# A change to a kernel

A Trainium2 kernel in raw Bass. Each change is traced through the code before it is run; then its result is given, and at the end why.

## The inputs

From the reference program:

~~~python
D_MODEL = 1024
BATCH = 1
SEQ = 512
DEPTH = 2
HEAD_DIM = 64
N_HEADS_A = D_MODEL // (2 * HEAD_DIM)
N_KV_GROUPS = 2
HEADS_PER_GROUP = N_HEADS_A // N_KV_GROUPS
A_WIDTH = N_HEADS_A * HEAD_DIM
KV_WIDTH = N_KV_GROUPS * HEAD_DIM
ROPE_DIM = HEAD_DIM // 4
ROPE_THETA = 500000.0
CMP_BLOCK = 32
CMP_STRIDE = 16
CMP_HIDDEN = 2 * HEAD_DIM
SEL_BLOCK = 64
SEL_TOPK = 16
WINDOW = 512
Q_CHUNK = 128
N_BRANCH = 3
CONV_WIDTH = 3
B_WIDTH = D_MODEL - A_WIDTH
P_IN = A_WIDTH + 6 * KV_WIDTH + N_BRANCH * N_HEADS_A + 3 * B_WIDTH
POOL_WINDOWS = (2, 4, 8, 16)
POOL_GROUP = D_MODEL // len(POOL_WINDOWS)
D_FF = 2816
N_EVEN = (DEPTH + 1) // 2
N_ODD = DEPTH // 2
EPS = 1e-6
NEG = -1e30
kernel_name = 'hybrid_nsa_shortconv_pool_macaron'
_drawn_inputs = setup_inputs
def setup_inputs(seed: int = 0) -> dict:
    key = jax.random.key(seed)
    ks = jax.random.split(key, 20)
    f32 = jnp.float32
    def nrm(k, shape, fan_in):
        return jax.random.normal(k, shape, f32) * (fan_in ** -0.5)
    def gain(k, shape):
        return 1.0 + 0.02 * jax.random.normal(k, shape, f32)
    x = jax.random.normal(ks[0], (BATCH, SEQ, D_MODEL), f32)
    positions = jnp.broadcast_to(jnp.arange(SEQ, dtype=jnp.int32), (BATCH, SEQ))
    return {
        'x': x,
        'positions': positions,
        'ffn_norm': gain(ks[1], (DEPTH, 2, D_MODEL)),
        'ffn_w_gate': nrm(ks[2], (DEPTH, 2, D_MODEL, D_FF), D_MODEL),
        'ffn_w_up': nrm(ks[3], (DEPTH, 2, D_MODEL, D_FF), D_MODEL),
        'ffn_w_down': nrm(ks[4], (DEPTH, 2, D_FF, D_MODEL), D_FF),
        'mix_norm': gain(ks[5], (DEPTH, D_MODEL)),
        'hyb_w_in': nrm(ks[6], (N_EVEN, D_MODEL, P_IN), D_MODEL),
        'hyb_q_norm': gain(ks[7], (N_EVEN, HEAD_DIM)),
        'hyb_k_norm': gain(ks[8], (N_EVEN, N_BRANCH, HEAD_DIM)),
        'hyb_cmp_pos': 0.02 * jax.random.normal(ks[9], (N_EVEN, 2, CMP_BLOCK, HEAD_DIM), f32),
        'hyb_cmp_w1': nrm(ks[10], (N_EVEN, 2, CMP_BLOCK * HEAD_DIM, CMP_HIDDEN), CMP_BLOCK * HEAD_DIM),
        'hyb_cmp_w2': nrm(ks[11], (N_EVEN, 2, CMP_HIDDEN, HEAD_DIM), CMP_HIDDEN),
        'hyb_conv_w': nrm(ks[12], (N_EVEN, CONV_WIDTH, B_WIDTH), CONV_WIDTH),
        'hyb_w_out': nrm(ks[13], (N_EVEN, A_WIDTH + B_WIDTH, D_MODEL), A_WIDTH + B_WIDTH),
        'pool_w': nrm(ks[14], (N_ODD, len(POOL_WINDOWS), POOL_GROUP, POOL_GROUP), POOL_GROUP),
        'pool_scale': 0.5 + 0.05 * jax.random.normal(ks[15], (N_ODD, D_MODEL), f32),
    }
def setup_inputs(seed=0):
    import zlib
    import numpy as np
    out = dict(_drawn_inputs(seed))
    spreads = {}
    factors = {'ffn_norm': 3.444,
     'hyb_q_norm': 8.0,
     'hyb_k_norm': 8.0,
     'hyb_cmp_pos': 8.0,
     'pool_scale': 8.0}
    for name, (base, spread) in spreads.items():
        noise = np.random.default_rng([zlib.crc32(name.encode()), seed]).standard_normal(out[name].shape)
        drawn = base * np.exp(spread * noise) if base else spread * noise
        out[name] = jnp.asarray(drawn.astype(out[name].dtype))
    for name, factor in factors.items():
        out[name] = (out[name] * factor).astype(out[name].dtype)
    return out
~~~

## The kernel

This version passes the check below. Parts that the changes do not touch are left out, as marked.

~~~python
from contextlib import ExitStack
import numpy as np
import concourse.bass as bass
from concourse import mybir
F32 = mybir.dt.float32
F32R = mybir.dt.float32r
BF16 = mybir.dt.bfloat16
I32 = mybir.dt.int32
ALU = mybir.AluOpType
ACT = mybir.ActivationFunctionType
AX_X = mybir.AxisListType.X
P = 128
# ... lines 13 to 16 left out
KF = F // P
KH2 = KF // 2
DH = 64
# ... lines 20 to 22 left out
NCP = 32
# ... lines 24 to 31 left out
FIRST, LAST = 2, KF // 2 - 1
STEPS = LAST - FIRST + 1
FORMS = 7
HALVES = STEPS - 1
TAIL_TILES = KF - 2 * HALVES
H = T // 2
WP = KD * P
UNITS = 8 + FORMS * STEPS + 2 * HALVES + KD
U_FFN = {0: 0}
U_MIX = U_FFN[0] + UNITS
U_LOOP = U_MIX + 6
U_OUT = U_LOOP + 16
U_FFN[1] = U_OUT + KD
U_FFN[2] = U_FFN[1] + UNITS
U_TAIL = U_FFN[2] + UNITS - 2
U_GROUP = (U_TAIL + 1, U_TAIL + 3, U_TAIL + 4, U_TAIL + 5)
U_FFN[3] = U_TAIL + 6
U_END = U_FFN[3] + UNITS
BLOCKS = [KD] * U_END
DMAS = [1] * U_END
STARTS = (0, U_MIX, U_FFN[2], U_FFN[3])
SLOT = [(n - max(at for at in STARTS if at <= n)) % 4 for n in range(U_END)]
W_AT = [n % 3 * WP for n in range(U_END)]
def u_form(ffn, s, m):
    return U_FFN[ffn] + 8 + (FORMS + 2) * (s - FIRST) + m
def u_half(ffn, h, i):
    return u_form(ffn, FIRST + h, FORMS + i)
def u_last(ffn, d):
    return u_form(ffn, LAST, FORMS + d) + (ffn == 2 and d == KD - 1)
FORM_OF = {u_form(ffn, s, m): (ffn, s, m) for ffn in range(4) for s in range(FIRST, LAST + 1) for m in range(FORMS)}
HALF_OF = {u_half(ffn, h, i): (ffn, h, i) for ffn in range(4) for h in range(HALVES) for i in range(2)}
LAST_OF = {u_last(ffn, d): (ffn, d) for ffn in range(4) for d in range(KD)}
MADE_AS = {3: 1, 4: 2, 2: 3, 5: 4}
def step_landed_by(ffn, s):
# ... lines 66 to 72 stand in the diff
    return step_landed_by(ffn, LAST - 1 if d < 4 else LAST) + 32
for ffn in range(4):
    for j in range(UNITS + (4 if ffn == 2 else 0)):
        n = U_FFN[ffn] + j
        if j >= 8:
            DMAS[n] = 0
    for d in range(KD):
        BLOCKS[u_last(ffn, d)] = TAIL_TILES
for n in U_GROUP:
    BLOCKS[n] = 4
for u in range(4):
    DMAS[U_LOOP + 4 * u] = 2
for u in range(KD):
    DMAS[U_OUT + u] = 3
def landed_by(n):
    return 16 * sum(DMAS[m] for m in range(n + 1) if SLOT[m] == SLOT[n])
XG_OF = {version: version for version in range(6)}
WINDOWS = (2, 4, 8, 16)
BAND_AT = (0, 129, 260, 395)
N_BAND = 538
SUMS_OF = {1: 1, 2: 2, 3: 3, 5: 4}
COPY_ORDER = (0, 1, 4, 3, 2, 5, 6, 7)
FIRST_ORDER = (1, 0, 2, 3, 4, 5, 6, 7)
STATS = ["x0", "x1", "ks", "kw", "q0", "q1", "q2", "kc", "q3", "x2", "x3", "x4", "x5"]
AUX = ["gains", "rows", "t_vs", "t_vw", "t_gates", "t_hid", "w2", "rot_kc", "t_vc"]
LAST_P = 23
ROTATED = {"ks": (0, 1), "kw": (1, 1), "q0": (0, 2), "q3": (0, 5)}
OUT_PARTS = ((0, 2), (2, 4), (4, 6), (6, 7))
# ... lines 101 to 108 left out
def shape_constants():
    c = np.zeros((P, N_CONST + 2 * N_BAND), np.float32)
    r = np.arange(P)
    c[:, C_ID:C_ID + P] = np.eye(P)
# ... lines 113 to 121 left out
    c[:, C_MASK:C_MASK + P] = np.where(r[None, :] > r[:, None], NEG, 0.0)
    n = np.arange(NCP)
    for q in range(NQ):
        bad = (16 * n[None, :] + 31 > q * P + r[:, None]) | (n[None, :] >= NC)
        c[:, C_CMASK + q * NCP:C_CMASK + (q + 1) * NCP] = np.where(bad, NEG, 0.0)
    c[:, C_VALID] = r >= 31
    c[:, C_SEL:C_SEL + 24] = r[:, None] % 32 == np.arange(24)[None, :]
    for g, w in enumerate(WINDOWS):
        later = np.arange(P - 1 + w)[None, :] - r[:, None]
        inside = (later >= 0) & (later < w)
        counts = np.minimum(np.arange(P - 1 + w) + 1, w)[None, :]
        for at, many in ((0, w), (N_BAND, counts)):
            c[:, N_CONST + at + BAND_AT[g]:N_CONST + at + BAND_AT[g] + P - 1 + w] = inside / many - (later == 0)
    return c
def circle_parts():
    out, rest = [], 2 * np.pi
    for bits in (9, 20):
        part = np.floor(rest * 2.0 ** bits) / 2.0 ** bits
        out.append(float(part))
        rest -= part
    return out + [float(np.float32(rest))]
PI_PARTS = circle_parts()
ROUND = 1.5 * 2.0 ** 23
# ... lines 145 to 148 left out
def build(nc, A, out):
    with ExitStack() as ctx:
        def sb(name, shape, dt=F32, where=ctx):
            return where.enter_context(nc.sbuf_tensor(name, shape, dt))
        def sem(name):
            return ctx.enter_context(nc.semaphore(name))
# ... lines 155 to 179 left out
        ang, turns, step_ = sin_t[:, 0:T], cos_t[:, 0:T], raw[:, 3, KH2 * P - T:KH2 * P]
# ... lines 181 to 278 left out
        angle_ready = sem("angle_ready")
# ... lines 280 to 312 left out
        c_max_step = sem("c_max_step")
        c_shifted = sem("c_shifted")
        c_total_step = sem("c_total_step")
        c_exp_done = sem("c_exp_done")
        c_sum_step = sem("c_sum_step")
        c_scale_ready = sem("c_scale_ready")
        c_p_scaled = sem("c_p_scaled")
        c_pt_done = sem("c_pt_done")
        c_pt_ready = sem("c_pt_ready")
        pt_by_act = sem("pt_by_act")
        pt_by_dve = sem("pt_by_dve")
        pv_done = sem("pv_done")
        o_hi_ready = sem("o_hi_ready")
        o_lo_ready = sem("o_lo_ready")
        band_landed = sem("band_landed")
        z_done = sem("z_done")
        z_by_act = sem("z_by_act")
        z_by_dve = sem("z_by_dve")
        band_done = sem("band_done")
        out_turned = sem("out_turned")
        out_copied = sem("out_copied")
        out_stored = sem("out_stored")
        step_landed = [sem(f"step_landed{b}") for b in range(2)]
        half_landed = sem("half_landed")
        mix_landed = sem("mix_landed")
        x_scaled = sem("x_scaled")
        t_step = sem("t_step")
        t_made = sem("t_made")
# ... lines 341 to 347 stand in the diff
        pair_scaled = sem("pair_scaled")
        last_scaled = sem("last_scaled")
        pair_silu = sem("pair_silu")
        pair_product = sem("pair_product")
        turn_hi_ready = sem("turn_hi_ready")
        turn_lo_ready = sem("turn_lo_ready")
        part_added = sem("part_added")
        ident = consts[:, C_ID:C_ID + P]
        ones = consts[:, C_ONE:C_ONE + P]
        block_ones = consts[:, C_BLK:C_BLK + P]
        rot = consts[:, C_ROT:C_ROT + P]
        freq = consts[:, C_FREQ:C_FREQ + 1]
        select = consts[:, C_SEL:C_SEL + 24]
        raw_flat = raw[:, :, :].rearrange("p s w -> p (s w)")
        s1 = raw_flat[:, 4 * WP:5 * WP]
        raw_c = scratch[:, :, :].rearrange("p s w -> p (s w)")
        def weight(w, n, first, end):
            return w[:, W_AT[n] + first:W_AT[n] + end]
        def step_at(s):
            return raw_flat[:, 0:4 * WP] if (s - FIRST) % 2 else raw_b[:, :]
        def last_at(half):
            return step_at(LAST - 1 + half)[:, 0:TAIL_TILES * 4 * P]
        def quarter_row(s, a, kh):
            return step_at(s)[:, (2 * a + kh) * WP:(2 * a + kh + 1) * WP]
        def quarter(s, a, kh):
            return as_form(quarter_row(s, a, kh))
        def as_form(w):
            return w.rearrange("p (m k f) -> p m k f", m=2, f=P)
# ... lines 376 to 395 left out
        def q_of(ffn, s):
            return STEPS * ffn + s - FIRST
# ... lines 398 to 443 left out
        def _(sp):
# ... lines 445 to 448 left out
            def load(n, i, *parts):
                at_least(sp, lo_ready, n - 3 + 4 * i)
                for dst, src in parts:
                    sp.dma_start(dst, src).then_inc(raw_landed[SLOT[n]], 16)
# ... lines 453 to 494 left out
            def load_last(ffn, half):
                sp.wait_ge(lo_ready, u_form(ffn, LAST - 1 + half, 6) + 1)
                w = A["ffn_w_down"][ffn // 2, ffn % 2][:, half * 4 * P:(half + 1) * 4 * P]
                each = TAIL_TILES // 2
                for part_ in range(2):
                    f = 2 * HALVES + part_ * each
                    sp.dma_start(last_at(half)[:, part_ * each * 4 * P:(part_ + 1) * each * 4 * P].rearrange("p (k c) -> p k c", k=each),
                                 blocks_of(w[f * P:(f + each) * P, :])).then_inc(step_landed[(LAST - 1 + half - FIRST) % 2], 16)
            def load_forms(ffn):
# ... lines 504 to 507 left out
                for s in range(FIRST + 2, LAST + 1):
# ... lines 509 to 584 left out
        def _(pe):
# ... lines 586 to 590 left out
            def stat(index, weights, source, cols_=T):
                at_least(pe, ms_ready, index)
                mm(ps_stat[:, 0:cols_], weights, source, start=True, stop=True).then_inc(stat_done, 1)
# ... lines 594 to 765 left out
            def last_round(ffn, version_out):
# ... lines 767 to 774 left out
                pe.wait_ge(turn_lo_ready, q_of(ffn, LAST))
# ... lines 776 to 779 left out
                pe.wait_ge(turn_lo_ready, q_of(ffn, LAST) + 1)
# ... lines 781 to 797 left out
            def run_ffn(ffn, version, version_out):
                up(ffn, version, 0, True)
                up(ffn, version, 1, False)
                for s in range(FIRST, LAST + 1):
                    for m in range(FORMS):
                        form(ffn, s, m)
                    if s < LAST:
# ... lines 805 to 833 left out
            def turn_values(name, count, source):
                aux_start(name)
                pe.wait_ge(proj_scaled, count)
                for q in range(NQ):
                    t = nc.tensor.transpose(ps_aux[:, q * P:(q + 1) * P], source[:, q * P:(q + 1) * P], ident)
# ... lines 839 to 1057 left out
                    pe.wait_ge(x_ready, KD * 4 + KD)
                for k in range(2):
                    mix(2, b, k)
            pe.wait_ge(lo_ready, U_GROUP[3] + 1)
            pe.wait_ge(xg_lo_ready, KD * XG_OF[4] + 7)
            for b in range(NQ - 1):
                mix(3, b, 0)
            token_sums()
            pe.wait_ge(ms_ready, STATS.index("x4") + 1)
            mix(2, NQ - 1, 0)
            mix(2, NQ - 1, 1).then_inc(unit_done, 1)
            mix(3, NQ - 1, 0)
            pe.wait_ge(xg_lo_ready, KD * XG_OF[4] + 8)
            for b in range(NQ):
                mix(3, b, 1).then_inc(z_done if b < NQ - 1 else unit_done, 1)
            pe.wait_ge(band_landed, 16 * 3)
            for d in range(KD):
                band_product(d)
            run_ffn(3, 5, 6)
        @block.scalar
        def _(act):
            def copy(dst, src):
                return nc.scalar.copy(dst, src)
            def split(n, i=0):
                n += 4 * i
                at_least(act, unit_done, n - 2)
                if n in FORM_OF:
                    ffn, s, m = FORM_OF[n]
# ... lines 1086 to 1092 stand in the diff
                    act.wait_ge(half_landed, half_landed_by(*HALF_OF[n][:2]))
                elif n in LAST_OF:
                    ffn, d = LAST_OF[n]
                    act.wait_ge(step_landed[(LAST - 1 + d // 4 - FIRST) % 2], last_landed_by(ffn, d))
                elif n in U_GROUP:
                    act.wait_ge(mix_landed, 16 * 4)
                else:
                    act.wait_ge(raw_landed[SLOT[n]], landed_by(n))
                source, shaped = split_shapes(n)
                copy(shaped(weight(w_hi, n, 0, BLOCKS[n] * P)), source).then_inc(hi_ready, 1)
            def negate(ffn, s):
                act.wait_ge(step_landed[(s - FIRST) % 2], step_landed_by(ffn, s))
                a21 = quarter_row(s, 1, 0)
                nc.scalar.activation(a21, a21, ACT.Copy, scale=-1.0).then_inc(negated, 1)
                act.wait_ge(lo_ready, u_form(ffn, s - 1, 3) + 1)
# ... lines 1108 to 1114 stand in the diff
                                     scale=cols[:, bass.ds(gain + d, 1)]).then_inc(xg_hi_ready, 1)
            def take_x(version, d, gain, odd=None):
                at_least(act, ss_step, KD * version + d - 1)
                act.wait_ge(x_ready, KD * version + d + 1)
                if gain is not None:
                    xg_high(d, gain)
                nc.scalar.activation(square_of(d % 2 if odd is None else odd), tile_of(x_t, d),
                                     ACT.Square).then_inc(sq_ready, 1)
            def sums_high(version):
                act.wait_ge(ss_step, KD * (version + 1))
                copy(ss_parts[:, 0, :], ss[:, :]).then_inc(ss_hi_ready, 1)
            def root(name, width, cols_=T, i=0):
                index = STATS.index(name) + i
                act.wait_ge(stat_done, index + 1)
                at_least(act, root_ready, index)
                query = name[0] == "q"
                nc.scalar.activation(ms[:, 0:cols_], ps_stat[:, 0:cols_], ACT.Sqrt, scale=1.0 if query else 1.0 / width,
                                     bias=eps_q_col if query else eps_col[:, :]).then_inc(ms_ready, 1)
            def scale_x(ffn, c, gain):
                x = x_t[:, :].rearrange("p (h k c) -> p h k c", h=2, k=4)
                for h in range(2):
                    for k in range(2):
                        at = gain + 4 * h + 2 * c + k
                        last = nc.scalar.activation(scaled_x(c)[:, h, k, :], x[:, h, 2 * c + k, :], ACT.Copy,
                                                    scale=cols[:, at:at + 1])
                last.then_inc(x_scaled, 1)
            def x_forms_high(ffn, c):
                act.wait_ge(t_made, 2 * ffn + c + 1)
                copy(quarters_of_x(xt_hi)[:, :, 2 * c:2 * c + 2, :], differences(c)).then_inc(xt_hi_ready, 1)
            def first_pairs(ffn):
                n, f = U_FFN[ffn], 4 * ffn
                def silu(u):
                    act.wait_ge(gate_scaled, f + u + 1)
                    nc.scalar.activation(work[:, u % 2, :], work[:, u % 2, :], ACT.Silu).then_inc(silu_ready, 1)
                def high(u):
                    act.wait_ge(a_ready, f + u + 1)
                    copy(tile_of(turn_hi, u), work[:, u % 2, :]).then_inc(act_hi_ready, 1)
                if ffn in (0, 3):
                    if ffn == 3:
                        silu(0)
                    x_forms_high(ffn, 0)
                    if ffn == 0:
                        silu(0)
                    else:
                        split(n + 6)
                    x_forms_high(ffn, 1)
                    if ffn == 0:
                        split(n + 5)
                        split(n + 6)
                    high(0)
# ... lines 1165 to 1170 stand in the diff
                    split(n + 5)
                    silu(0)
                    high(0)
                    split(n + 6)
# ... lines 1175 to 1186 stand in the diff
            def pair_of_silu(q):
                act.wait_ge(last_scaled, q + 1)
                nc.scalar.activation(pair_gu[:, 0, :, :], pair_gu[:, 0, :, :], ACT.Silu).then_inc(pair_silu, 1)
            def pair_high(ffn, s):
                at = turn_at(2 * s)
                act.wait_ge(pair_product, q_of(ffn, s) + 1)
                copy(turn_hi[:, at:at + 2 * T], work[:, :, :].rearrange("p a t -> p (a t)")).then_inc(turn_hi_ready, 1)
            def snapshot(ffn, s, m, dst):
                act.wait_ge(unit_done, u_form(ffn, s, m) + 1)
                copy(dst, ps_s[:, s % 2 + 2 * (m == 3), :].rearrange("p (m c) -> p m c", m=2)).then_inc(snapped, 1)
            def step(ffn, s):
                q, n = q_of(ffn, s), u_form(ffn, s, 0)
                if s > FIRST:
                    split(n + 2)
                if s == FIRST:
                    act.wait_ge(xt_lo_ready, 2 * ffn + 2)
                else:
                    act.wait_ge(pair_product, q)
                snapshot(ffn, s, 0, pair_gu[:, :, 0, H:T])
                if s == FIRST:
# ... lines 1207 to 1218 stand in the diff
                    split(n + 9)
                    pair_of_silu(q)
                    pair_high(ffn, s)
                    split(n + 10)
                if ffn == 0 and s == LAST - 2:
                    rope_tables()
                    nc.scalar.preload_act_table(ACT.Silu)
            def last_round(ffn, version_out, gain):
                pair_of_silu(q_of(ffn, LAST))
                split(u_last(ffn, 2))
                pair_high(ffn, LAST)
                for d in range(KD if ffn != 2 else KD - 2):
                    if d < KD - 1 and u_last(ffn, d) + 3 < U_END:
                        split(u_last(ffn, d) + 3)
                    if ffn < 3:
                        take_x(version_out, d, gain, d % 2)
            def square_tokens(h, q):
                act.wait_ge(x_landed[NQ * h + q], 16)
                at = NQ * h + q
                nc.scalar.activation(squared_tokens[at], x_in[:, q, h * T:(h + 1) * T], ACT.Square,
                                     accum_out=sums_t[:, at:at + 1]).then_inc(token_sq, 1)
            def first_high(d):
                if d == 0:
                    act.wait_ge(x_ready, 1)
                else:
                    act.wait_ge(x_turned, d + 1)
                nc.scalar.activation(tile_of(xg_hi, d), turned_banks[d] if d else tile_of(x_t, 0), ACT.Copy,
                                     scale=cols[:, R_FFN + d:R_FFN + d + 1]).then_inc(xg_hi_ready, 1)
# ... lines 1247 to 1251 left out
            def run_ffn(ffn, version, version_out, gain):
# ... lines 1253 to 1275 left out
                for s in range(FIRST, LAST + 1):
                    step(ffn, s)
                last_round(ffn, version_out, gain)
            def rope_tables():
# ... lines 1280 to 1284 left out
                nc.scalar.activation(turns, ang, ACT.Abs).then_inc(trig_ready, 1)
                nc.scalar.activation(sin_t[:, 0:T], ang, ACT.Sin).then_inc(trig_ready, 1)
                act.wait_ge(trig_ready, 2)
                nc.scalar.activation(cos_t[:, 0:T], turns, ACT.Sin, scale=-1.0,
# ... lines 1289 to 1305 left out
            def square(name, dst, src, i=0):
                act.wait_ge(stat_done, STATS.index(name) + i)
                nc.scalar.activation(dst, src, ACT.Square).then_inc(head_sq, 1)
# ... lines 1309 to 1322 left out
            def fetch_partner(name, i=0):
                slot_ = ROTATED[name][0]
                act.wait_ge(gained, head_tiles(name) + i)
                for g in range(2):
                    for low, high in ((0, 8), (8, 0)):
                        act.dma_start(partner[g * DH + low:g * DH + low + 8, slot_, :],
                                      work[g * DH + high:g * DH + high + 8, slot_, :]).then_inc(partner_landed[slot_], 16)
# ... lines 1330 to 1483 left out
        def _(dve):
            tt = nc.vector.tensor_tensor
            stt = nc.vector.scalar_tensor_tensor
            ts = nc.vector.tensor_scalar
            steps = [0]
            def then(ins):
                steps[0] += 1
                ins.then_inc(dve_step, 1)
                dve.wait_ge(dve_step, steps[0])
            def split(n, i=0):
                n += 4 * i
                dve.wait_ge(hi_ready, n + 1)
                source, shaped = split_shapes(n)
                tt(shaped(weight(w_lo, n, 0, BLOCKS[n] * P)), source, shaped(f32(weight(w_hi, n, 0, BLOCKS[n] * P))),
                   ALU.subtract).then_inc(lo_ready, 1)
            def sums_low(version):
                dve.wait_ge(ss_hi_ready, SUMS_OF[version])
                tt(ss_parts[:, 1, :], ss[:, :], f32(ss_parts[:, 0, :]), ALU.subtract).then_inc(ss_lo_ready, 1)
            def invert(name, dst, cols_=T, i=0):
# ... lines 1503 to 1505 left out
                nc.vector.reciprocal(dst, ms[:, 0:cols_]).then_inc(root_ready, 1)
            def xg_low(version, d, gain):
                dve.wait_ge(xg_hi_ready, KD * XG_OF[version] + d + 1)
                stt(tile_of(xg_lo, d), tile_of(x_t, d), cols[:, bass.ds(gain + d, 1)], f32(tile_of(xg_hi, d)),
                    ALU.mult, ALU.subtract).then_inc(xg_lo_ready, 1)
# ... lines 1511 to 1514 left out
            def x_forms(ffn, c):
# ... lines 1516 to 1521 left out
                tt(t[:, 0, :, :], b11, b12, ALU.subtract).then_inc(t_step, 1)
                tt(t[:, 2, :, :], b22, b12, ALU.subtract)
                dve.wait_ge(t_step, 2 * i + 1)
                stt(t[:, 1, :, :], t[:, 0, :, :], -1.0, b22, ALU.mult, ALU.subtract).then_inc(t_step, 1)
                dve.wait_ge(t_step, 2 * i + 2)
                tt(t[:, 3, :, :], b21, t[:, 1, :, :], ALU.add).then_inc(t_made, 1)
            def x_forms_low(ffn, c):
                dve.wait_ge(xt_hi_ready, 2 * ffn + c + 1)
                tt(quarters_of_x(xt_lo)[:, :, 2 * c:2 * c + 2, :], differences(c), f32(quarters_of_x(xt_hi)[:, :, 2 * c:2 * c + 2, :]),
                   ALU.subtract).then_inc(xt_lo_ready, 1)
            def sum_1(ffn):
                dve.wait_ge(step_landed[0], step_landed_by(ffn, FIRST))
                dve.wait_ge(lo_ready, U_FFN[ffn] + 8)
                stt(s1, quarter_row(FIRST, 1, 0), -1.0, quarter_row(FIRST, 1, 1), ALU.mult, ALU.subtract).then_inc(s_made, 1)
            def sum_3(ffn):
                dve.wait_ge(s_made, 4 * ffn + 1)
                a21 = quarter_row(FIRST, 1, 0)
                tt(a21, quarter_row(FIRST, 0, 0), a21, ALU.subtract).then_inc(s_made, 1)
            def sum_2(ffn):
# ... lines 1541 to 1543 left out
                tt(a11, a11, s1, ALU.add).then_inc(s_made, 1)
            def sum_4(ffn):
# ... lines 1546 to 1548 left out
                tt(a12, a12, quarter_row(FIRST, 0, 0), ALU.add).then_inc(s_made, 1)
            def first_pairs(ffn, version):
# ... lines 1551 to 1565 left out
                def low_of(u):
                    dve.wait_ge(act_hi_ready, f + u + 1)
                    tt(tile_of(turn_lo, u), work[:, u % 2, :], f32(tile_of(turn_hi, u)), ALU.subtract).then_inc(act_lo_ready, 1)
# ... lines 1569 to 1585 left out
                    invert("x5", rstd[:, :])
                    gate_of(0)
                    up_of(0)
                    x_forms(ffn, 0)
                    split(n + 5)
                    x_forms(ffn, 1)
                else:
                    sums_low(version)
                    split(n + 2)
                    x_forms(ffn, 0)
                    split(n + 3)
                    x_forms(ffn, 1)
                    invert(f"x{version}", rstd[:, :])
                    split(n + 4)
                    gate_of(0)
                    up_of(0)
                    split(n + 5)
                product_of(0)
                if ffn == 0:
                    positions()
                    angles()
                if ffn in (0, 3):
                    split(n + 6)
                    gate_of(1)
                    x_forms_low(ffn, 0)
                    up_of(1)
                    low_of(0)
                    product_of(1)
# ... lines 1614 to 1632 stand in the diff
                    gate_of(1)
                    up_of(1)
                    split(n + 6)
                    product_of(1)
                    x_forms_low(ffn, 1)
                    low_of(1)
                    split(n + 7)
                    gate_of(2)
                    sum_1(ffn)
                    sum_3(ffn)
                    up_of(2)
                    split(n + 8)
                    product_of(2)
                    sum_2(ffn)
                    low_of(2)
                    gate_of(3)
                    split(n + 9)
                    sum_4(ffn)
                    up_of(3)
                    split(n + 10)
                product_of(3)
                low_of(3)
            def in_halves(ap):
                return ap.rearrange("p (m c) -> p m c", m=2)
            def rstd_of(first, *shape):
                ap = rstd[:, first:first + H]
                for _ in shape:
                    ap = ap.unsqueeze(1)
                return ap.to_broadcast([P, *shape, H])
            def add_to(ffn, s, m, dst):
                dve.wait_ge(unit_done, u_form(ffn, s, m) + 1)
                dve.wait_ge(snapped, 3 * q_of(ffn, s) + {1: 1, 4: 3, 5: 2}[m])
                tt(dst, in_halves(ps_s[:, s % 2 + 2 * (m != 4), :]), dst, ALU.add).then_inc(added, 1)
# ... lines 1666 to 1673 left out
            def pair_low(ffn, s):
                at = turn_at(2 * s)
                dve.wait_ge(turn_hi_ready, q_of(ffn, s) + 1)
                tt(turn_lo[:, at:at + 2 * T], work[:, :, :].rearrange("p a t -> p (a t)"), f32(turn_hi[:, at:at + 2 * T]),
                   ALU.subtract).then_inc(turn_lo_ready, 1)
            def add_half(ffn, h, i):
# ... lines 1680 to 1683 left out
                for e in range(2):
                    x = tile_of(x_t, h % 2 * 4 + 2 * i + e)
                    stt(x, half_bank(2 * i + e), 0.5, x, ALU.mult, ALU.add).then_inc(part_added, 1)
            def step(ffn, s):
# ... lines 1688 to 1707 left out
                if s < LAST:
# ... lines 1709 to 1713 left out
            def last_round(ffn, version_out, gain):
                product(q_of(ffn, LAST))
                split(u_last(ffn, 2))
                pair_low(ffn, LAST)
# ... lines 1718 to 1729 left out
            def add_last(ffn, d):
# ... lines 1731 to 1733 left out
                for h in range(parts):
                    each = T // parts
                    x = x_t[:, d * T + h * each:d * T + (h + 1) * each]
                    stt(x, ps_y[:, d % 2, h * each:(h + 1) * each], 0.5, x, ALU.mult, ALU.add).then_inc(x_ready, 1)
# ... lines 1738 to 1744 left out
            def first_low(d):
                dve.wait_ge(xg_hi_ready, FIRST_ORDER.index(d) + 1)
                stt(tile_of(xg_lo, d), turned_banks[d] if d else tile_of(x_t, 0), cols[:, R_FFN + d:R_FFN + d + 1], f32(tile_of(xg_hi, d)),
                    ALU.mult, ALU.subtract).then_inc(xg_lo_ready, 1)
            def first_rstd():
# ... lines 1750 to 1752 left out
                tt(root_t, sums_t[:, 0:NQ], sums_t[:, NQ:2 * NQ], ALU.add).then_inc(ss_step, KD)
# ... lines 1754 to 1756 left out
                for q in range(NQ):
                    last = ts(work2[:, q * P:(q + 1) * P], ident, rstd_t[:, q:q + 1], None, ALU.mult)
# ... lines 1759 to 1762 left out
            def angles():
# ... lines 1764 to 1767 left out
                ts(ang, pos_f[:, :], freq, None, ALU.mult).then_inc(angle_ready, 1)
                dve.wait_ge(angle_ready, 1)
            def sum_squares():
                dve.wait_ge(sq_ready, KD * 5)
                then(tt(sq_tiles[:, 0:4, :], sq_tiles[:, 0:4, :], sq_tiles[:, 4:8, :], ALU.add))
                split(U_FFN[3] + 2)
                then(tt(sq_tiles[:, 0:2, :], sq_tiles[:, 0:2, :], sq_tiles[:, 2:4, :], ALU.add))
                tt(ss[:, :], sq_tiles[:, 0, :], sq_tiles[:, 1, :], ALU.add).then_inc(ss_step, KD)
            def run_ffn(ffn, version, version_out, gain):
                first_pairs(ffn, version)
                for s in range(FIRST, LAST + 1):
# ... lines 1779 to 1783 left out
            then(nc.vector.memset(half[:, :], float(np.pi / 2)))
# ... lines 1785 to 1796 left out
            def scaled(n, p, dst, src_rows=slice(0, P), i=0):
                dve.wait_ge(unit_done, n + 1 + 4 * i)
                bank = ps_y[:, 0, :] if p == LAST_P else ps_s[:, p % 4, :]
                tt(dst, bank[src_rows, :], rstd[src_rows, :], ALU.mult).then_inc(proj_scaled, 1)
            def gain_and_norm(name, gain, dst, cols_=T, i=0):
                dve.wait_ge(root_ready, STATS.index(name) + 1 + i)
                stt(dst, dst, cols[:, gain:gain + 1], ss[:, 0:cols_], ALU.mult, ALU.mult).then_inc(gained, 1)
            def rope(name, dst, i=0):
                slot_, count = ROTATED[name]
                turn_ = head_tiles(name) - (name == "q3")
                dve.wait_ge(partner_landed[slot_], 64 * count + 64 * i)
                dve.wait_ge(m1_ready, head_tiles(name) + i)
                tt(dst, partner[:, slot_, :], sin_t[:, 0:T], ALU.mult).then_inc(rope_step, 1)
                dve.wait_ge(rope_step, turn_ + i)
                tt(dst, dst, m1[:, :], ALU.add).then_inc(rope_ready, 1)
# ... lines 1812 to 1818 left out
            def gelu_argument():
# ... lines 1820 to 1823 left out
                then(tt(arg, x, x, ALU.mult))
                then(ts(arg, arg, 0.044715, 1.0, ALU.mult, ALU.add))
                tt(arg, arg, x, ALU.mult).then_inc(gelu_in, 1)
            def gelu_result():
                x, arg = hid[:, 0, :], hid[:, 1, :]
                dve.wait_ge(gelu_tanh, 1)
                then(stt(arg, arg, 1.0, x, ALU.add, ALU.mult))
                ts(x, arg, 0.5, None, ALU.mult).then_inc(hid_ready, 1)
# ... lines 1832 to 1860 left out
            ts(gates_in, gate[:, 0, :], 1.0, None, ALU.add).then_inc(aux_free, 1)
            dve.wait_ge(aux_free, AUX.index("t_gates") + 1)
            then(nc.vector.reciprocal(gates_in, gates_in))
            cmp_gates = gate[:, 1, 0:24].rearrange("p (h b) -> p h b", b=3)[:, :, 0]
            then(ts(cmp_gates, cmp_gates, consts[:, C_VALID:C_VALID + 1], None, ALU.mult))
            def project_four(b, i, extra=None):
# ... lines 1867 to 1871 left out
                for u in range(4):
# ... lines 1873 to 1883 left out
                    if u == 2:
# ... lines 1885 to 1890 left out
                        ts(y, v, conv_w(2), None, ALU.mult).then_inc(conv_step, 1)
                        dve.wait_ge(conv_step, 4 * b + 2 + 4 * i)
                        stt(y[:, 1:T], v[:, 0:T - 1], conv_w(1), y[:, 1:T], ALU.mult, ALU.add).then_inc(conv_step, 1)
                        dve.wait_ge(conv_step, 4 * b + 3 + 4 * i)
                        stt(y[:, 2:T], v[:, 0:T - 2], conv_w(0), y[:, 2:T], ALU.mult, ALU.add).then_inc(conv_step, 1)
# ... lines 1896 to 1914 left out
            def convolved_low(j, at):
                dve.wait_ge(ob_hi_ready, j + 1)
                tt(tile_of(ob_lo, j), at, f32(tile_of(ob_hi, j)), ALU.subtract).then_inc(ob_lo_ready, 1)
# ... lines 1918 to 1926 left out
            def kc_rope():
# ... lines 1928 to 1930 left out
                for g in range(2):
                    part = slice(g * NCP, (g + 1) * NCP)
                    s_at = sin_t[:, :].rearrange("p (n e) -> p n e", e=16)[:, 1:NCP + 1, 15]
                    last = tt(kc[:, part], ps_aux[:, part], s_at, ALU.mult)
# ... lines 1935 to 1940 left out
                for g in range(2):
                    rows_, part = slice(g * DH, (g + 1) * DH), slice(g * NCP, (g + 1) * NCP)
                    last = tt(keys_c[rows_, part], kc[rows_, part], kcm[rows_, 1, part], ALU.add)
                last.then_inc(rope_ready, 1)
            def maxima(j, s):
# ... lines 1946 to 1949 left out
                nc.vector.reduce_max(m[:, 0:2], ps_s[:, 2 * (s % 2):2 * (s % 2) + 2, 0:width], AX_X,
                                     negate=True).then_inc(negmax_ready, 1)
            def maxima_c(j):
# ... lines 1953 to 1955 left out
                tt(probs_c, scores_of_c, small_c[:, 4, :].unsqueeze(2).to_broadcast([P, 2 * NQ, NCP]),
                   ALU.subtract).then_inc(c_shifted, 1)
# ... lines 1958 to 1965 left out
            def scales(j, s):
# ... lines 1967 to 1972 left out
                ts(p, p, m[:, 4:5], gate[:, 1, at:at + 1], ALU.mult, ALU.mult).then_inc(scale_ready, 1)
# ... lines 1974 to 1979 left out
            def output_low(j, half_of):
                dve.wait_ge(o_hi_ready, 2 * j + half_of + 1)
                at = j * T + half_of * 2 * P
                tt(o_lo[:, at:at + 2 * P], ps_aux[:, half_of * 2 * P:(half_of + 1) * 2 * P], f32(o_hi[:, at:at + 2 * P]),
                   ALU.subtract).then_inc(o_lo_ready, 1)
# ... lines 1985 to 2013 left out
            for d in range(KD):
                split(U_OUT + d + 2)
                dve.wait_ge(unit_done, U_OUT + d + 1)
                tt(tile_of(x_t, d), ps_s[:, 2 + d % 2, :], tile_of(x_t, d), ALU.add).then_inc(x_ready, 1)
# ... lines 2018 to 2020 left out
            def scale_tokens(half, b):
                ts(z_t[:, b, half * T:(half + 1) * T], z_banks[half][b], rstd_t[:, b:b + 1], None,
                   ALU.mult).then_inc(z_by_dve, 1)
            def add_pooled(d):
                dve.wait_ge(band_done, d + 1)
                stt(tile_of(x_t, d), band_banks[d], cols[:, R_PSC + d:R_PSC + d + 1], tile_of(x_t, d), ALU.mult,
                    ALU.add).then_inc(x_ready, 1)
# ... lines 2028 to 2035 left out
            tt(ss[:, :], ss[:, :], square_of(KD - 1), ALU.add).then_inc(token_total, 1)
# ... lines 2037 to 2052 left out
            split(U_FFN[3] + 1)
            for d in range(3, KD):
                add_pooled(d)
                xg_low(5, d - 1, R_FFN + 24)
            xg_low(5, KD - 1, R_FFN + 24)
            run_ffn(3, 5, 6, None)
            end_low()
        @block.gpsimd
        def _(pool):
            tt = nc.gpsimd.tensor_tensor
            ts = nc.gpsimd.tensor_scalar
            steps = [0]
            def then(ins):
                steps[0] += 1
                ins.then_inc(pool_step, 1)
                pool.wait_ge(pool_step, steps[0])
            def sums(version, tiles=KD):
                for d in range(tiles):
                    pool.wait_ge(sq_ready, KD * (version - 1) + d + 1)
                    if d == 0:
                        at_least(pool, stat_done, STATS.index(f"x{version}"))
                        nc.gpsimd.tensor_copy(ss[:, :], square_of(d)).then_inc(ss_step, 1)
                    else:
                        pool.wait_ge(ss_step, KD * version + d)
                        tt(ss[:, :], ss[:, :], square_of(d), ALU.add).then_inc(ss_step, KD - d if d == tiles - 1 else 1)
            def cosine(name, slot_, i=0):
                pool.wait_ge(gained, head_tiles(name) + i)
                at_least(pool, rope_ready, head_tiles(name) - 1 + i)
# ... lines 2081 to 2113 stand in the diff
            nc.gpsimd.memset(ptc[:, :], 0.0)
            nc.gpsimd.memset(keys_c[:, :], 0.0)
            nc.gpsimd.memset(partner[:, :, :], 0.0)
            then(nc.gpsimd.memset(gate_w[:, :, :], 0.0))
            nc.gpsimd.memset(prob[:, :, :].rearrange("p c (g t) -> p c g t", g=2)[:, :, :, T - 1:TE], 0.0).then_inc(mix_zeroed, 1)
            pool.wait_ge(gate_w_landed, 16)
            tt(gate_w[:, :, 0:24], gate_raw[:, :, :], cols[:, R_MIX:R_MIX + KD].unsqueeze(2).to_broadcast([P, KD, 24]),
               ALU.mult).then_inc(gate_w_ready, 1)
            pool.wait_ge(trig_ready, 3)
            def blocks(c):
                pool.wait_ge(proj_scaled, 3 + c)
                pool.wait_ge(odd_ready, c + 1)
                e = prob[:, c, :].rearrange("p (g m b e) -> p g b m e", g=2, b=8, e=2)
                dst = qf[:, c * 2 * T:(c + 1) * 2 * T].rearrange("p (j g n) -> p g j n", g=2, n=NCP)
                for g in range(2):
                    for a in range(2):
                        at = R_POS + 16 * c + 8 * a
                        tt(dst[:, g, 8 * a:8 * a + 8, :], e[:, g, :, a:a + NCP, 0],
                           cols[:, at:at + 8].unsqueeze(2).to_broadcast([P, 8, NCP]), ALU.add).then_inc(blk_step, 1)
            cosine("ks", 0)
            blocks(0)
            blocks(1)
            cosine("kw", 1)
            with pool.Fori(0, 3) as i:
                cosine("q0", 0, i)
            pool.wait_ge(gained, head_tiles("kc"))
            for g in range(2):
                part = slice(g * NCP, (g + 1) * NCP)
                c_at = cos_t[:, :].rearrange("p (n e) -> p n e", e=16)[:, 1:NCP + 1, 15]
                last = tt(kcm[:, 1, part], kcv[:, 0, part], c_at, ALU.mult)
            last.then_inc(m1_ready, 1)
            cosine("q3", 0)
            def scale_second(j, s):
# ... lines 2147 to 2149 left out
                ts(p, p, small[:, s % 2, 5:6], gate[:, 1, j * 3 + c * 24 + 13 + of:j * 3 + c * 24 + 14 + of], ALU.mult,
# ... lines 2151 to 2155 left out
            def split_low(n):
                pool.wait_ge(hi_ready, n + 1)
                tt(weight(w_lo, n, 0, KD * P), raw[:, SLOT[n], 0:KD * P], f32(weight(w_hi, n, 0, KD * P)),
                   ALU.subtract).then_inc(lo_ready, 1)
# ... lines 2160 to 2166 left out
            def all_form_sums(ffn):
                for s in range(FIRST + 1, LAST + 1):
                    form_sums(ffn, s)
# ... lines 2170 to 2177 left out
def kernel(**inputs):
# ... lines 2179 to 2182 left out
    for name in _INS + ["consts"]:
        a = shape_constants() if name == "consts" else np.ascontiguousarray(inputs[name])
# ... lines 2185 to 2189 left out
~~~

## The check

Each version is built for the chip and then run in the instruction-level simulator with its race detector on. The run must end, and the outputs must be finite and agree with the reference within bounds. A version can fail by a data race, a semaphore race, a deadlock, NaN or inf, wrong values, a read of memory that it has not written, or a refusal by the build. The simulator fills memory that was never written with NaN and refuses most reads of bytes that still belong to an earlier tile. The race detector takes semaphore waits and drains, with what follows from them, as order. Queue order serves between TensorE's matmuls and transposes, except in the row-tile case below; on another engine it does not order a compute instruction's write after an earlier compute instruction's read, whatever the distance. It also counts as data races, when nothing orders them, two engines on one PSUM bank and 32-partition quadrant, reads included; two matmuls from different row tiles of one tiling mode into one bank and quadrant; and two Pool instructions in which different Q7 cores both read or both write the same 16 partitions, the cores being counted from each operand's start partition. A wait on an engine's compute instruction covers its earlier compute instructions. Most reads of SBUF or PSUM bytes last written under another tensor's name are refused, padding included.

## Change 1, to the kernel above

~~~diff
--- before.py
+++ after.py
@@ -66,7 +66,7 @@
     each = 128 * len(range(FIRST + (s - FIRST) % 2, LAST + 1, 2)) + 32
     return ffn * each + 128 * ((s - FIRST) // 2 + 1)
 def summed_by(ffn, s, count):
-    return 16 * (4 * ((STEPS - 1) * ffn + s - FIRST - 1) + count)
+    return 16 * (4 * ((STEPS - 1) // 2 * ffn + (s - FIRST - 1) // 2) + count)
 def half_landed_by(ffn, h):
     return 32 * (HALVES * ffn + h + 1)
 def last_landed_by(ffn, d):
@@ -341,7 +341,7 @@
         xt_hi_ready = sem("xt_hi_ready")
         xt_lo_ready = sem("xt_lo_ready")
         s_made = sem("s_made")
-        s_summed = sem("s_summed")
+        s_summed = [sem(f"s_summed{b}") for b in range(2)]
         negated = sem("negated")
         snapped = sem("snapped")
         added = sem("added")
@@ -1086,7 +1086,7 @@
                     if m in MADE_AS and s == FIRST:
                         act.wait_ge(s_made, 4 * ffn + MADE_AS[m])
                     elif m in MADE_AS:
-                        act.wait_ge(s_summed, summed_by(ffn, s, MADE_AS[m]))
+                        act.wait_ge(s_summed[s % 2], summed_by(ffn, s, MADE_AS[m]))
                     else:
                         act.wait_ge(step_landed[(s - FIRST) % 2], step_landed_by(ffn, s))
                 elif n in HALF_OF:
@@ -1108,7 +1108,7 @@
                 if s - 1 == FIRST:
                     act.wait_ge(s_made, 4 * ffn + 3)
                 else:
-                    act.wait_ge(s_summed, summed_by(ffn, s - 1, 3))
+                    act.wait_ge(s_summed[(s - 1) % 2], summed_by(ffn, s - 1, 3))
                 nc.scalar.activation(s1, quarter_row(s, 1, 1), ACT.Copy, scale=-1.0).then_inc(negated, 1)
             def xg_high(d, gain):
                 nc.scalar.activation(tile_of(xg_hi, d), tile_of(x_t, d), ACT.Copy,
@@ -1165,6 +1165,12 @@
                     silu(1)
                     split(n + 7)
                     high(1)
+                    split(n + 8)
+                    silu(2)
+                    split(n + 9)
+                    high(2)
+                    split(n + 10)
+                    silu(3)
                 else:
                     x_forms_high(ffn, 0)
                     x_forms_high(ffn, 1)
@@ -1175,12 +1181,12 @@
                     silu(1)
                     high(1)
                     split(n + 7)
-                silu(2)
-                split(n + 8)
-                high(2)
-                split(n + 9)
-                silu(3)
-                split(n + 10)
+                    silu(2)
+                    split(n + 8)
+                    high(2)
+                    split(n + 9)
+                    silu(3)
+                    split(n + 10)
             def last_high(ffn):
                 act.wait_ge(a_ready, 4 * ffn + 4)
                 copy(tile_of(turn_hi, 3), work[:, 1, :]).then_inc(act_hi_ready, 1)
@@ -1207,12 +1213,12 @@
                     last_high(ffn)
                 split(n + 3)
                 split(n + 4)
+                if s < LAST:
+                    negate(ffn, s + 1)
                 snapshot(ffn, s, 2, pair_gu[:, :, 0, 0:H])
                 split(n + 5)
                 snapshot(ffn, s, 3, pair_gu[:, :, 1, 0:H])
                 split(n + 6)
-                if s < LAST:
-                    negate(ffn, s + 1)
                 split(n + 7)
                 split(n + 8)
                 if s < LAST:
@@ -1614,19 +1620,19 @@
                     split(n + 7)
                     low_of(1)
                     x_forms_low(ffn, 1)
+                    split(n + 8)
                     gate_of(2)
-                    split(n + 8)
                     sum_1(ffn)
                     sum_3(ffn)
                     up_of(2)
+                    split(n + 9)
                     product_of(2)
                     sum_2(ffn)
                     low_of(2)
+                    split(n + 10)
                     gate_of(3)
-                    split(n + 9)
                     up_of(3)
                     sum_4(ffn)
-                    split(n + 10)
                 else:
                     x_forms_low(ffn, 0)
                     low_of(0)
@@ -2081,33 +2087,39 @@
                 tt(m1[:, :], work[:, slot_, :], cos_t[:, 0:T], ALU.mult).then_inc(m1_ready, 1)
             nc.gpsimd.memset(sin_t[:, T:TE], 0.0)
             then(nc.gpsimd.memset(cos_t[:, T:TE], 0.0))
-            def form_sums(ffn, s):
+            def angle_passes(many, part):
+                if part == 0:
+                    pool.wait_ge(angle_ready, 1)
+                    then(ts(turns, ang, 1.0 / (2 * np.pi * many), ROUND, ALU.mult, ALU.add))
+                    then(ts(turns, turns, ROUND, None, ALU.subtract))
+                else:
+                    then(ts(step_, turns, PI_PARTS[part - 1] * many, None, ALU.mult))
+                    then(tt(ang, ang, step_, ALU.subtract))
+            def form_sums(ffn, s, many=None):
                 q = (STEPS - 1) * ffn + s - FIRST - 1
                 def add(dst, source):
-                    pool.dma_start(dst, source, accum_op=ALU.add).then_inc(s_summed, 16)
+                    pool.dma_start(dst, source, accum_op=ALU.add).then_inc(s_summed[s % 2], 16)
                 pool.wait_ge(negated, 2 * q + 2)
                 add(s1, quarter_row(s, 1, 0))
-                pool.wait_ge(s_summed, summed_by(ffn, s, 1))
+                if many:
+                    angle_passes(many, 0)
+                pool.wait_ge(s_summed[s % 2], summed_by(ffn, s, 1))
                 add(quarter_row(s, 1, 0), quarter_row(s, 0, 0))
-                pool.wait_ge(s_summed, summed_by(ffn, s, 2))
+                if many:
+                    angle_passes(many, 1)
+                pool.wait_ge(s_summed[s % 2], summed_by(ffn, s, 2))
                 pool.wait_ge(lo_ready, u_form(ffn, s, 0) + 1)
                 add(quarter_row(s, 0, 0), s1)
-                pool.wait_ge(s_summed, summed_by(ffn, s, 3))
+                if many:
+                    angle_passes(many, 2)
+                pool.wait_ge(s_summed[s % 2], summed_by(ffn, s, 3))
                 pool.wait_ge(lo_ready, u_form(ffn, s, 1) + 1)
                 add(quarter_row(s, 0, 1), quarter_row(s, 0, 0))
-            def turn_angles(many):
-                then(ts(turns, ang, 1.0 / (2 * np.pi * many), ROUND, ALU.mult, ALU.add))
-                then(ts(turns, turns, ROUND, None, ALU.subtract))
-                for part in PI_PARTS:
-                    then(ts(step_, turns, part * many, None, ALU.mult))
-                    then(tt(ang, ang, step_, ALU.subtract))
+                if many:
+                    angle_passes(many, 3)
             for s in range(FIRST + 1, LAST + 1):
-                form_sums(0, s)
+                form_sums(0, s, {FIRST + 1: 1024.0, FIRST + 2: 1.0}.get(s))
                 if s == FIRST + 2:
-                    pool.wait_ge(angle_ready, 1)
-                    turn_angles(1024.0)
-                if s == FIRST + 4:
-                    turn_angles(1.0)
                     ts(ang, ang, 3.1415925, -3.1415925, ALU.min, ALU.max).then_inc(turn_ready, 1)
             sums(1)
             nc.gpsimd.memset(vc_t[:, :], 0.0)
~~~

### Trace

1. The diff, hunk by hunk.
- `summed_by`: the count becomes per parity of s.
- `s_summed`: one semaphore becomes a list of two.
- ACT `split` and `negate`: they index it by `s % 2` and `(s - 1) % 2`.
- ACT `first_pairs`, ffn 0 and 3: the splits of n+8, n+9, n+10 move ahead of silu(2), high(2), silu(3). The other branch keeps its order, indented.
- ACT `step`: `negate(ffn, s + 1)` moves from after split(n+6) to after split(n+4). It touches a21 of the next step and `s1`.
- DVE `first_pairs`, ffn 0 and 3: split(n+8) goes before gate_of(2), split(n+9) before product_of(2), split(n+10) before gate_of(3).
- Pool: `turn_angles` is cut into `angle_passes` between the accumulating DMAs of s=3 and s=4. It touches `ang`, `turns`, `step_`, `pool_step`, `turn_ready`.

2. Numbers. F=2816 in the inputs gives KF=22, LAST=10, STEPS=9. Sums run for s=3..10, four DMAs of 16 each. Odd s (3,5,7,9) and even s (4,6,8,10) have four steps per ffn, so 256 per parity per ffn. New formula: s=3 → 16·(0+count), s=4 → the same on the other semaphore, s=7 → 16·(8+count), s=10 → 16·(12+count) with 256 as its fourth count. ffn 1, s=3 has base 16·4·4=256. Every value agrees with the increments on its semaphore.

3. Could increments of two DMAs meet one wait? The Trainium skill's DMA page says an intermediate count does not show which of two DMAs in flight on one semaphore has landed. With the earlier negate, `form_sums(s+1)` may issue its first add while the fourth add of s is in flight. They are on different parities, for instance s=3 on semaphore 1 and s=4 on semaphore 0. The next user of parity 1 is s=5, whose add waits on `negated`, raised by negate(5) in step 4. ACT passes split(n+5) of step 3 before that, and it waits for `summed_by(ffn, 3, 4)`, 64 for ffn 0. Within one step, Pool waits for each count before the next add. Only one DMA per semaphore is ever in flight across these waits.

4. Does the same hold at an ffn boundary? The last parity-1 sum is s=9, awaited by ACT in step 9 at split(n+5). ffn 1's negate(3) comes later on ACT. For parity 0, s=10's fourth count is awaited in step 10. Both are full before ffn 1 adds.

5. Does the earlier negate overwrite live bytes? Its first write is a21 of s+1, in the other buffer (`step_at` alternates `raw_b` and `raw_flat[:, 0:4096]`), after `step_landed`. Its second write is `s1`. Once `s1` is made, its readers in step s are form 3's two splits and the third add. `act.wait_ge(lo_ready, u_form(ffn, s - 1, 3) + 1)` covers both splits, since DVE's lo waits for ACT's hi. The wait for count 3 covers the third add; at FIRST, s_made 4·ffn+3 covers sum_2, since the order is sum_1, sum_3, sum_2. The fourth add reads a11 and writes a12 of step s and does not touch `s1`. Thus the removed implicit wait for count 4 protected only the shared semaphore.

6. Can the earlier negate lock up? It needs lo of form 3; ACT has already issued hi n+3 and n+4. DVE's step body is left out, but both before and after the change split(n+4) precedes snapshot 2 on ACT. A DVE wait for snapshot 2 ahead of split(n+3) is therefore the only possible cycle. The printed user of snapshot 2 is add_to with m=5, which also waits for form 5's matmuls and hence for split(n+5), which DVE does after split(n+3). Count 3 of s was already awaited by split(n+2) of step s when s>FIRST. Landing of s+1 depends on SP lines left out; the buffer it fills is freed by form 6 of s-1, an earlier step. No cycle appears in printed lines.

7. Are first_pairs' two queues consistent? ACT: 8, silu 2, 9, high 2, 10, silu 3. DVE: 8, gate 2, sum 1, sum 3, up 2, 9, product 2, sum 2, low 2, 10, gate 3, up 3, sum 4. By hand: hi 8 → lo 8 → gate 2 → silu 2 → hi 9 → lo 9 → product 2 → high 2; sum 2 → low 2; hi 10 waits s_made 3 (sum 2 is done) → lo 10 → gate 3 → silu 3 → product 3. Each edge points forward.

8. Weight slots: split(n+10) needs unit_done ≥ n+8, so unit n+7 must finish before gate_of(3). Might that unit need a bank released by gate_of(3)? The PE lines of `up` are left out. `ps_s` has four banks, and pairs alternate `work[:, u % 2]`; on that plan the eighth unit needs the up bank of pair 1, read by up_of(1), which is earlier on DVE. Its weights are split by n+7. split(n+9) needs unit n+6, whose bank falls to gate_of(1). No printed wait opposes it.

9. Sum hazards there: sum_1 waits lo_ready U+8 and follows split(n+8); sum_2 writes a11 after form 0's lo; sum_4 writes a12 after form 1's lo at n+9 and only reads a11, so form 2's split at n+10 is safe either side. work[0] is rewritten by gate_of(2) after low_of(0), and work[1] by gate_of(3) after low_of(1), which waited for high(1).

10. Angle arithmetic. For s=3, many=1024: part 0 forms `turns`, parts 1 to 3 subtract PI_PARTS[0..2]·1024. s=4 repeats with 1.0, then the clamp raises `turn_ready` once. It is the same operation order as two `turn_angles` calls. `then` waits after each instruction, so even Pool's own write-after-read is ordered. Immediates on SBUF operands fit Pool.

11. Who else touches those bytes now that passes start at s=3? `angle_ready` orders DVE's writing of `ang`. `step_` is columns 896..1407 of raw slot 3. If slots are 1408 wide, as its bound KH2·P suggests, that is flat 5120..5631, directly after `s1` (4096..5119). Unit 7's raw columns reach 5247 and overlap, but Pool has passed `negated` ≥ 2, which follows lo_ready 12, so that load and both splits are finished. The DMAs do not touch `ang`, `turns` or `step_`. ACT reads the tables in step 8, after the clamp.

12. Can Pool delay make a cycle? At s=3 it waits for `angle_ready`, raised by DVE just after product_of(0), long before negate(3). The passes otherwise wait only for Pool itself.

13. Names: all printed uses of `s_summed` are indexed; an unprinted bare use cannot be judged. One semaphore is added, total unseen.

14. Weighing: no fault follows. The riskiest new access is negate's write of `s1` while the fourth add of step s may be in flight; it is closed by the waits on form 3's lo and on count 3, with the parity semaphores closing the count. The version is expected to pass.

Verdict before the run: it passes the check (chance of passing: 87 in 100).

### Result

The version passed the check. It also gave the right result on a Trainium2 chip.

## Why change 1 passed

A near version failed with a semaphore race:

~~~text
SemaphoreRace: Pool (I-17679) increments semaphore 221:s_summed from 64 to 80 and is not ordered after Activation (I-12428)'s wait for it >= 64, which can be met by Pool (I-17673) (incremented it to 64) and also by this update: on hardware the wait may pass after either.
~~~

From that version to this one:

~~~diff
--- before.py
+++ after.py
@@ -67,5 +67,5 @@
     return ffn * each + 128 * ((s - FIRST) // 2 + 1)
 def summed_by(ffn, s, count):
-    return 16 * (4 * ((STEPS - 1) * ffn + s - FIRST - 1) + count)
+    return 16 * (4 * ((STEPS - 1) // 2 * ffn + (s - FIRST - 1) // 2) + count)
 def half_landed_by(ffn, h):
     return 32 * (HALVES * ffn + h + 1)
@@ -342,5 +342,5 @@
         xt_lo_ready = sem("xt_lo_ready")
         s_made = sem("s_made")
-        s_summed = sem("s_summed")
+        s_summed = [sem(f"s_summed{b}") for b in range(2)]
         negated = sem("negated")
         snapped = sem("snapped")
@@ -1087,5 +1087,5 @@
                         act.wait_ge(s_made, 4 * ffn + MADE_AS[m])
                     elif m in MADE_AS:
-                        act.wait_ge(s_summed, summed_by(ffn, s, MADE_AS[m]))
+                        act.wait_ge(s_summed[s % 2], summed_by(ffn, s, MADE_AS[m]))
                     else:
                         act.wait_ge(step_landed[(s - FIRST) % 2], step_landed_by(ffn, s))
@@ -1109,5 +1109,5 @@
                     act.wait_ge(s_made, 4 * ffn + 3)
                 else:
-                    act.wait_ge(s_summed, summed_by(ffn, s - 1, 3))
+                    act.wait_ge(s_summed[(s - 1) % 2], summed_by(ffn, s - 1, 3))
                 nc.scalar.activation(s1, quarter_row(s, 1, 1), ACT.Copy, scale=-1.0).then_inc(negated, 1)
             def xg_high(d, gain):
@@ -2099,19 +2099,19 @@
                 q = (STEPS - 1) * ffn + s - FIRST - 1
                 def add(dst, source):
-                    pool.dma_start(dst, source, accum_op=ALU.add).then_inc(s_summed, 16)
+                    pool.dma_start(dst, source, accum_op=ALU.add).then_inc(s_summed[s % 2], 16)
                 pool.wait_ge(negated, 2 * q + 2)
                 add(s1, quarter_row(s, 1, 0))
                 if many:
                     angle_passes(many, 0)
-                pool.wait_ge(s_summed, summed_by(ffn, s, 1))
+                pool.wait_ge(s_summed[s % 2], summed_by(ffn, s, 1))
                 add(quarter_row(s, 1, 0), quarter_row(s, 0, 0))
                 if many:
                     angle_passes(many, 1)
-                pool.wait_ge(s_summed, summed_by(ffn, s, 2))
+                pool.wait_ge(s_summed[s % 2], summed_by(ffn, s, 2))
                 pool.wait_ge(lo_ready, u_form(ffn, s, 0) + 1)
                 add(quarter_row(s, 0, 0), s1)
                 if many:
                     angle_passes(many, 2)
-                pool.wait_ge(s_summed, summed_by(ffn, s, 3))
+                pool.wait_ge(s_summed[s % 2], summed_by(ffn, s, 3))
                 pool.wait_ge(lo_ready, u_form(ffn, s, 1) + 1)
                 add(quarter_row(s, 0, 1), quarter_row(s, 0, 0))
~~~

The version separates negation from the wait that used to bound it. `negate(ffn, s + 1)` now stands before `split(n + 5)`, so it can raise `negated` before ACT waits for the fourth sum of step s. Pool can then issue the first add of step s+1 while that fourth add is still in flight, because `form_sums` ends without waiting for it.

What keeps this right is `.then_inc(s_summed[s % 2], 16)` with the per-parity count in `summed_by`. For s=3 the wait is 64 on one semaphore, while the first add of s=4 raises the other. The next add on the first semaphore, at s=5, needs a negation that ACT issues in step 4, after the wait in step 3.

The near version had one `s_summed`. Its message fits exactly: an increment from 64 to 80, likely the first add of s=4, was not ordered after ACT's wait for 64, likely `split(n + 5)` at s=3. The Trainium skill's DMA page gives the chip rule: two DMAs in flight on one semaphore can fill each other's count. In the original kernel, `negate` after `split(n + 6)` put that wait first. The `s1` bytes are kept safe by the waits for form 3's lo and for count 3.

The trace in hindsight. The forecast was right. Steps 3 and 5 decided it: step 3 found that adds of neighbouring steps can overlap and that parity keeps their counts apart, and step 5 saw that the removed count-4 wait had protected only the shared semaphore. Recounted, 64, 256 per parity and ffn, lo_ready 12, and columns 5120 to 5631 and 5247 hold. Steps 6 and 8 rested on the left-out DVE step, SP loads and PE `up` lines; step 11 on an inferred slot width of 1408; step 13 left a bare use of `s_summed` and the semaphore total open. The pass settles those build and deadlock doubts for this version, and the separate chip run gave the right result.

To carry over. When an edit moves a producer's signal ahead of a wait on a DMA completion count, check whether the next DMA can then be in flight on the same semaphore. If it can, and the wait takes only the earlier DMA's count, check that the two use different semaphores, each reused only after the earlier full count was awaited, or that the next DMA is issued only behind its own engine's wait for the earlier full count, as Pool does within one step.
